# A change to a kernel

A Trainium2 kernel in Tile. Each change is traced through the code before it is run; then its result is given, and at the end why.

## The inputs

From the reference program:

~~~python
D_MODEL = 1024
BATCH = 1
SEQ = 1024
DEPTH = 2
HEAD_DIM = 64
N_HEADS = D_MODEL // HEAD_DIM
D_FF = 4 * D_MODEL
DECAY_LORA = 64
AAA_LORA = 64
GATE_LORA = 160
N_SHIFT_MIX = 6
BLOCK_Q = 128
N_A_LAYERS = DEPTH // 2
N_B_LAYERS = DEPTH - N_A_LAYERS
NORM_EPS = 1e-6
GN_EPS = 64e-5
kernel_name = "rwkv7_fox_yoco_hybrid"
_drawn_inputs = setup_inputs
def setup_inputs(seed: int = 0) -> dict:
    key = jax.random.key(seed)
    ks = iter(jax.random.split(key, 40))
    D, H, N, F = D_MODEL, N_HEADS, HEAD_DIM, D_FF
    nA, nB = N_A_LAYERS, N_B_LAYERS
    nrm = lambda shape, s: s * jax.random.normal(next(ks), shape, jnp.float32)
    gain = lambda shape: 1.0 + nrm(shape, 0.05)
    decay_base = jnp.linspace(-6.5, -1.5, D, dtype=jnp.float32)
    inp = {}
    inp["x"] = jax.random.normal(next(ks), (BATCH, SEQ, D), jnp.float32)
    inp["rwkv_norm_g"] = gain((nA, D))
    inp["rwkv_mu"] = jax.random.uniform(next(ks), (nA, N_SHIFT_MIX, D), jnp.float32)
    inp["rwkv_w_rkv"] = nrm((nA, 3, D, D), D ** -0.5)
    inp["rwkv_w0"] = decay_base[None] + nrm((nA, D), 0.1)
    inp["rwkv_w1"] = nrm((nA, D, DECAY_LORA), D ** -0.5)
    inp["rwkv_w2"] = nrm((nA, DECAY_LORA, D), 0.1 * DECAY_LORA ** -0.5)
    inp["rwkv_a0"] = nrm((nA, D), 0.1)
    inp["rwkv_a1"] = nrm((nA, D, AAA_LORA), D ** -0.5)
    inp["rwkv_a2"] = nrm((nA, AAA_LORA, D), 0.1 * AAA_LORA ** -0.5)
    inp["rwkv_g1"] = nrm((nA, D, GATE_LORA), D ** -0.5)
    inp["rwkv_g2"] = nrm((nA, GATE_LORA, D), GATE_LORA ** -0.5)
    inp["rwkv_k_k"] = 0.85 + nrm((nA, D), 0.05)
    inp["rwkv_k_a"] = 1.0 + nrm((nA, D), 0.05)
    inp["rwkv_r_k"] = nrm((nA, H, N), 0.1)
    inp["rwkv_lnx_w"] = gain((nA, D))
    inp["rwkv_lnx_b"] = nrm((nA, D), 0.02)
    inp["rwkv_w_o"] = nrm((nA, D, D), 0.5 * D ** -0.5)
    inp["kv_norm_g"] = gain((D,))
    inp["kv_w"] = nrm((D, 2 * D + H), D ** -0.5)
    inp["kv_f_bias"] = jax.random.uniform(next(ks), (H,), jnp.float32, 0.5, 3.0)
    inp["k_norm_g"] = gain((H, N))
    inp["attn_norm_g"] = gain((nB, D))
    inp["attn_w_q"] = nrm((nB, D, D), D ** -0.5)
    inp["q_norm_g"] = gain((nB, H, N))
    inp["attn_w_o"] = nrm((nB, D, D), 0.5 * D ** -0.5)
    inp["mlp_norm_g"] = gain((DEPTH, D))
    inp["mlp_w_in"] = nrm((DEPTH, D, F), D ** -0.5)
    inp["mlp_w_out"] = nrm((DEPTH, F, D), 0.5 * F ** -0.5)
    return inp
def setup_inputs(seed=0):
    import zlib
    import numpy as np
    out = dict(_drawn_inputs(seed))
    spreads = {}
    factors = {'rwkv_w1': 8.0,
     'rwkv_w2': 8.0,
     'rwkv_a0': 4.564,
     'rwkv_a1': 4.69,
     'rwkv_a2': 4.699,
     'rwkv_k_k': 4.335,
     'rwkv_k_a': 3.537,
     'rwkv_lnx_w': 4.108,
     'rwkv_lnx_b': 8.0,
     'kv_norm_g': 4.897,
     'k_norm_g': 8.0,
     'attn_norm_g': 8.0,
     'q_norm_g': 8.0}
    for name, (base, spread) in spreads.items():
        noise = np.random.default_rng([zlib.crc32(name.encode()), seed]).standard_normal(out[name].shape)
        drawn = base * np.exp(spread * noise) if base else spread * noise
        out[name] = __import__('jax').numpy.asarray(drawn.astype(out[name].dtype))
    for name, factor in factors.items():
        out[name] = (out[name] * factor).astype(out[name].dtype)
    return out
~~~

## The kernel

This version passes the check below. Parts that the changes do not touch are left out, as marked.

~~~python
import math
from contextlib import ExitStack, nullcontext
import concourse.bass as bass
import concourse.tile as tile
from concourse import mybir
from concourse.masks import make_identity
F32 = mybir.dt.float32
F32R = mybir.dt.float32r
AF = mybir.ActivationFunctionType
ALU = mybir.AluOpType
AX = mybir.AxisListType
PSUM = bass.MemoryType.PSUM
DRAM = bass.MemoryType.DRAM
P = 128
T = 1024
D = 1024
H = 16
N = 64
NK = D // P
C = 64
NCH = T // C
HC = NCH // 2
F = 4096
# ... lines 24 to 31 left out
HALF = [slice(0, 64), slice(64, 128)]
# ... lines 33 to 50 left out
def copy_on(k, e, out, x):
    (k.nc.scalar.copy if e == "s" else engine(k, e).tensor_copy)(out, x)
def scale_on(k, e, out, x, col):
    if e == "s":
        k.nc.scalar.mul(out, x, col)
    else:
        engine(k, e).tensor_scalar(out, x, col, None, op0=ALU.mult)
# ... lines 58 to 74 left out
def load_cols(k, a, pool, ps, which):
    nc = k.nc
    if which == 0:
        k.col = {}
    vec = lambda ap: ap.rearrange("(c p) -> c p", p=P)
    heads = lambda ap: ap.rearrange("h (e f) -> (h e f)", f=1)
    groups = [[("rwkv_norm_g", vec(a["rwkv_norm_g"][0])),
               ([f"mu{j}" for j in range(6)], a["rwkv_mu"][0].rearrange("j (c p) -> (j c) p", p=P))],
              [("a0", vec(a["rwkv_a0"][0])), ("k_k", vec(a["rwkv_k_k"][0])),
               ("k_a", vec(a["rwkv_k_a"][0])), ("r_k", vec(heads(a["rwkv_r_k"][0]))),
               ("kv_norm_g", vec(a["kv_norm_g"])), ("attn_norm_g", vec(a["attn_norm_g"][0])),
               ("k_norm_g", vec(heads(a["k_norm_g"]))), ("q_norm_g", vec(heads(a["q_norm_g"][0]))),
               ("mlp_norm_g0", vec(a["mlp_norm_g"][0])), ("mlp_norm_g1", vec(a["mlp_norm_g"][1]))]]
    for g, group in list(enumerate(groups))[which:which + 1]:
# ... lines 89 to 99 left out
        for i, name in enumerate(names):
            k.col[name] = cols[:, 8 * i:8 * i + 8]
        if g == 0:
            for j in range(6):
                t1 = k.const.tile([P, NK], F32, name=f"c_mug{j}")
                nc.vector.tensor_tensor(t1, k.col[f"mu{j}"], k.col["rwkv_norm_g"], op=ALU.mult)
                t2 = k.const.tile([P, NK], F32, name=f"c_nmug{j}")
                nc.vector.tensor_tensor(t2, k.col["rwkv_norm_g"], t1, op=ALU.subtract)
                k.col[f"mug{j}"], k.col[f"nmug{j}"] = t1, t2
# ... lines 109 to 112 left out
    def derive(name, src, mul, add):
        t = k.const.tile([P, NK], F32, name="c_" + name)
        nc.vector.tensor_scalar(t, k.col[src], mul, add, op0=ALU.mult, op1=ALU.add)
        k.col[name] = t
    derive("k_a1", "k_a", -0.5, 1.0)
    derive("k_ah", "k_a", 0.5, 0.0)
    derive("k_kh", "k_k", 0.5, 0.0)
    derive("a0h", "a0", 0.5, 0.0)
    derive("q_norm_g8", "q_norm_g", 0.125, 0.0)
def rwkv_keep(k):
    cp, dr = k.const, k.dram
    k.sc = cp.tile([P, NK, NCH], F32, name="sc")
    k.ns2 = cp.tile([P, NK, NCH], F32, name="ns2")
    k.bon = cp.tile([P, NK, NCH], F32, name="bon")
    k.d_KR = dr.tile([NCH, P, NK, 2, C], F32, name="d_KR")
    k.d_BK = dr.tile([NCH, P, NK, 2, C], F32, name="d_BK")
    k.d_N = [dr.tile([P, HC, C], F32, name=f"d_N{i}") for i in range(2 * NK)]
    k.d_E = [dr.tile([P, HC, C + 1], F32, name=f"d_E{i}") for i in range(2 * NK)]
    k.d_T = dr.tile([NK * 64, 32, 32], F32, name="d_T")
    k.d_B = dr.tile([NK * 64, 32, 32], F32, name="d_B")
# ... lines 133 to 166 stand in the diff
    col = {n: a[:, p:p + 1] for n, a in k.col.items()}
    H3 = [P, HC, C]
    def tl(tag, **kw):
        return w.tile(H3, F32, tag=tag, name=tag, **kw)
# ... lines 171 to 180 stand in the diff
    nc.scalar.activation(Em, L, AF.Exp, scale=0.5 * EXPH)
    nc.scalar.dma_start(k.d_E[2 * p + hf], E)
    nc.gpsimd.tensor_copy(k.sc[:, p, cc], E[:, :, C])
    KK = pool.tile(H3, F32, tag="v", name="KK")
    BK = w.tile([P, HC, 2, C], F32, tag="BK", name="BK", bufs=2)
    sq = tl("sq", bufs=2)
    nc.scalar.activation(sq, kt, AF.Square, scale=col["k_k"])
    nc.vector.scalar_tensor_tensor(KK, kt, col["k_k"], E[:, :, 0:C], op0=ALU.mult, op1=ALU.mult)
    nc.sync.dma_start(k.d_KR[cc, :, p, 0].rearrange("c q t -> q c t"), KK)
    M, a1 = tl("M"), tl("a1")
    nc.vector.tensor_tensor(M, kt, Em, op=ALU.mult)
    nc.vector.tensor_scalar(a1, a, 1.0, col["k_kh"], op0=ALU.add, op1=ALU.mult)
    nc.vector.tensor_tensor(BK[:, :, 0, :], M, a1, op=ALU.mult)
    nc.scalar.activation(a, a, AF.Identity, scale=col["k_ah"], bias=col["k_a1"])
    nc.vector.tensor_tensor(BK[:, :, 1, :], M, a, op=ALU.mult)
    nc.sync.dma_start(k.d_BK[cc, 0:64, p].rearrange("c q b t -> q c b t"), BK[0:64])
# ... lines 197 to 212 stand in the diff
    E = pool.tile([P, HC, C + 1], F32, tag="o", name="Er", bufs=3)
    k.nc.sync.dma_start(E, k.d_E[2 * p + hf])
    kt = pool.tile([P, HC, C], F32, tag="v", name="kr")
    for h, hs in enumerate(HALF):
        k.nc.sync.dma_start(kt[hs], k.d_BK[cc, hs, p, 1 - h].rearrange("c q t -> q c t"))
    return E, kt
def receptance(k, p, hf, o, E, kt):
    nc = k.nc
    cc = slice(HC * hf, HC * hf + HC)
    r = o.rearrange("p (c t) -> p c t", t=C)
    E = E[:, :, 1:C + 1]
# ... lines 224 to 230 stand in the diff
    for u in range(8):
        for h in range(2):
            for d in range(2):
                s0 = u % 4 * 32 + (h * 2 + d) * HC
                q = 64 * h + 32 * d
                nc.sync.dma_start(Nb[s0:s0 + HC, u // 4],
                                  k.d_N[8 * b + u][q:q + 32, :, 32 * d:32 * d + 32].rearrange("i c t -> c i t"))
    ones = Tb.rearrange("p g t m -> p g (t m)")
    nc.gpsimd.memset(ones, 0.0)
    nc.gpsimd.memset(ones[:, :, 0:1024:33], 1.0)
    for j in range(31):
        n, m = 31 - j, j + 1
        S = [P, 2, n, m]
        nc.vector.tensor_tensor(Tm[:, :, 0:n, 0:m], Nb[:, :, j, j + 1:32].unsqueeze(3).broadcast_to(S),
                                Tb[:, :, j:j + 1, 0:m].broadcast_to(S), op=ALU.mult)
        nc.vector.tensor_tensor(Tb[:, :, j + 1:32, 0:m], Tb[:, :, j + 1:32, 0:m], Tm[:, :, 0:n, 0:m], op=ALU.add)
    for g in range(2):
        r0 = (2 * b + g) * P
        nc.vector.tensor_copy(Tm[:, g], Tb[:, g].rearrange("p t m -> p m t"))
        nc.sync.dma_start(k.d_T[r0:r0 + P], Tm[:, g])
        nc.sync.dma_start(k.d_B[r0:r0 + P], Tb[:, g])
def rec_pools(k, ctx, a):
    nc, tc = k.nc, k.tc
    k.rc = ctx.enter_context(tc.tile_pool(name="rc", bufs=1, reuse_waits="tile"))
    k.rw = ctx.enter_context(tc.tile_pool(name="rw", bufs=2, reuse_waits="tile"))
# ... lines 256 to 259 left out
    k.psA = ctx.enter_context(tc.tile_pool(name="rpA", bufs=3, space=PSUM, reuse_waits="tile"))
    k.KRB, k.TT = [], []
    for i in range(2):
        with tc.issue_after(k.gate_end.ins) if i else nullcontext():
            kr = k.rz.tile([P, 2, T], F32, tag=f"KRz{i}", name=f"KRz{i}")
            k.KRB.append([kr[:, j].rearrange("p (c b t) -> p c b t", b=2, t=C) for j in range(2)])
            tt = k.rc.tile([P, NK, 2, C], F32, name=f"TT{i}")
            nc.gpsimd.memset(tt, 0.0)
            k.TT.append(tt)
    k.mask = k.rc.tile([P, 4, 2, C], F32, name="mask")
    nc.gpsimd.memset(k.mask, 1.0)
    for half in range(2):
        for kr in range(2):
            m = k.mask[half * 64:half * 64 + 64, :, kr, :]
            nc.gpsimd.affine_select(out=m, in_=m, pattern=[[0, 4], [1, C]], compare_op=ALU.is_ge,
                                    fill=0.0, base=(0 if kr else -1), channel_multiplier=-1)
    k.lnw = k.rc.tile([P, NK, C], F32, name="lnw")
    k.lnb = k.rc.tile([P, NK, C], F32, name="lnb")
    for t, ap in ((k.lnw, a["rwkv_lnx_w"][0]), (k.lnb, a["rwkv_lnx_b"][0])):
        v = ap.rearrange("(p h v) -> h p v", h=2, v=C)
        for h in range(2):
            nc.sync.dma_start(t[64 * h:64 * h + 64], v[h:h + 1].broadcast_to([64, NK, C]))
# ... lines 282 to 284 left out
    def matmul(self, *args, **kw):
        return self.tc.keep_in_program_order(self.tc.nc.tensor.matmul(*args, **kw))
    def transpose(self, *args):
        return self.tc.keep_in_program_order(self.tc.nc.tensor.transpose(*args))
QUART = [slice(0, 32), slice(64, 96)]
def rec_values(k, c):
# ... lines 291 to 293 left out
    for h in range(2):
        nc.sync.dma_start(Z[HALF[1 - h], :, h], v[h])
        if c == 0:
            nc.gpsimd.memset(Z[HALF[h], :, h], 0.0)
    return Z
def rec_load(k, c):
    nc, w = k.nc, k.rw
    (KR, BK), TT = k.KRB[c % 2], k.TT[c % 2]
    B11 = k.rc.tile([P, NK, 32], F32, tag="B11", name="B11")
    BT2 = k.rc.tile([P, NK, 32], F32, tag="BT2", name="BT2")
    nc.sync.dma_start(KR, k.d_KR[c])
    nc.sync.dma_start(BK, k.d_BK[c])
    AE = w.tile([P, NK, 2, 2, C], F32, tag="AE", name="AE")
    BKt = w.tile([P, NK, P], F32, tag="BKt", name="BKt")
    return dict(c=c, KR=KR, TT=TT, BK=BK, B11=B11, BT2=BT2, AE=AE, BKt=BKt)
def rec_load_blocks(k, s):
    nc, c, TT, B11, BT2 = k.nc, *(s[n] for n in ("c", "TT", "B11", "BT2"))
# ... lines 311 to 317 stand in the diff
        nc.sync.dma_start(BT2[QUART[h]], dT[r1[h]])
    for h in range(2):
        for d, r in ((0, r0[h]), (1, r1[h])):
            q = 64 * h + 32 * d
            nc.sync.dma_start(TT[q:q + 32, :, h, 32 * d:32 * d + 32], dT[r])
    for q in QUART:
        nc.gpsimd.tensor_tensor(B11[q], B11[q], k.ns2[q, :, c:c + 1].broadcast_to([32, NK, 32]), op=ALU.mult)
def rec_blocks(k, s, p4):
    aps = [k.psA.tile([P, 4, 2, C], F32, tag="psA", name="ap") for _ in HALF]
    for j in range(4):
        for ap, hs in zip(aps, HALF):
            k.pe.matmul(ap[:, j], s["BK"][hs, 4 * p4 + j], s["KR"][hs, 4 * p4 + j], start=True, stop=True)
    for h, ap in enumerate(aps):
        k.nc.vector.tensor_tensor(s["AE"][:, 4 * p4:4 * p4 + 4, h], ap, k.mask, op=ALU.mult)
def rec_turn(k, s, p4):
    tp = k.psA.tile([P, 4, P], F32, tag="psA", name="tp")
    for j in range(4):
        k.pe.transpose(tp[:, j], s["BK"][:, 4 * p4 + j].rearrange("p b t -> p (b t)"), k.ident)
    k.nc.scalar.copy(s["BKt"][:, 4 * p4:4 * p4 + 4], tp)
def rec_corner(k, s):
# ... lines 338 to 340 left out
    op = k.psA.tile([P, NK, 32], F32, tag="psA", name="op")
# ... lines 342 to 344 left out
    for q in QUART:
        nc.scalar.copy(O1[q], op[q])
    if c:
        for i, eng in enumerate((nc.vector, nc.gpsimd)):
            for h, hs in enumerate(HALF):
                sc = k.sc[hs, :, c - 1:c].broadcast_to([64, NK, C])
                eng.tensor_tensor((AE[hs, :, h, 0], KR[hs, :, 1])[i], KR[hs, :, i], sc, op=ALU.mult)
def rec_corner2(k, s):
    op2 = k.psA.tile([P, NK, 32], F32, tag="psA", name="op2")
# ... lines 354 to 356 left out
    for h, q in enumerate(QUART):
        k.nc.scalar.copy(s["TT"][q, :, h, 32:64], op2[q])
def rec_solve(k, s, Z):
    nc, c = k.nc, s["c"]
    pp = k.psC.tile([P, NK, C], F32, tag="psC", name="pp")
    for p in range(NK):
        for h, hs in enumerate(HALF):
            k.pe.matmul(pp[hs, p], s["AE"][:, p, h, 0, :], Z[:, p, h, :], start=True, stop=True)
    Ps = k.rw.tile([P, NK, C], F32, tag="Ps", name="Ps")
    nc.scalar.copy(Ps, pp)
    yp = s["yp"] = k.psY.tile([P, NK, C], F32, tag="psY", name="yp")
    if c:
        for p in range(NK):
            for h, hs in enumerate(HALF):
                k.pe.matmul(yp[hs, p], s["KR"][hs, p, 1, :], Z[hs, p, h, :], start=p == 0, stop=False)
    sa = k.psC.tile([P, NK, C], F32, tag="psC", name="sa")
    for p in range(NK):
        for h, hs in enumerate(HALF):
            k.pe.matmul(sa[hs, p], s["TT"][:, p, h, :], Ps[:, p], start=True, stop=True)
    for h, hs in enumerate(HALF):
        nc.vector.tensor_tensor(Z[hs, :, h], sa[hs], k.ns2[hs, :, c:c + 1].broadcast_to([64, NK, C]), op=ALU.mult)
def rec_state(k, s, Z, Zn, St):
    nc, c = k.nc, s["c"]
    u = k.psC.tile([P, NK, C], F32, tag="psC", name="u")
    for p in range(NK):
        for h, hs in enumerate(HALF):
            k.pe.matmul(u[hs, p], s["BKt"][:, p, hs], Z[:, p, h, :], start=True, stop=True)
    for h, hs in enumerate(HALF):
        if St is None:
            nc.vector.tensor_copy(Zn[hs, :, h], u[hs])
        else:
            nc.vector.tensor_tensor(Zn[hs, :, h], u[hs], St[hs], op=ALU.add)
    if c == NCH - 2:
        return None
    Sn = k.rw.tile([P, NK, C], F32, tag="St", name="St")
    for h, hs in enumerate(HALF):
        nc.gpsimd.tensor_tensor(Sn[hs], Zn[hs, :, h], k.sc[hs, :, c:c + 1].broadcast_to([64, NK, C]), op=ALU.mult)
    return Sn
def rec_out(k, s, Z):
    c = s["c"]
    for p in range(NK):
        for h, hs in enumerate(HALF):
            k.pe.matmul(s["yp"][hs, p], s["AE"][:, p, h, 1, :], Z[:, p, h, :], start=c == 0 and p == 0,
                        stop=p == NK - 1)
def rec_norm(k, s):
# ... lines 402 to 412 left out
    nc.vector.tensor_tensor(Y, yp, m.unsqueeze(2).broadcast_to(S3), op=ALU.subtract)
    sq = w1.tile(S3, F32, tag="ysq", name="ysq")
    nc.scalar.activation(sq, Y, AF.Square)
    var = w.tile([P, NK], F32, tag="var", name="var")
    nc.vector.tensor_reduce(var, sq, axis=AX.X, op=ALU.add)
    rs = w.tile([P, NK], F32, tag="rsd", name="rsd")
    rsqrt_small(k, w, rs, var, 1.0 / C, 64e-5)
    nc.vector.tensor_tensor(Y, Y, rs.unsqueeze(2).broadcast_to(S3), op=ALU.mult)
# ... lines 421 to 430 left out
    zp = k.psA.tile([P, NK, C], F32, tag="psA", name="zp")
    for p in range(NK):
        for h, hs in enumerate(HALF):
# ... lines 434 to 438 left out
def stage_recurrence(k, a, tile_of, gates):
    nc, tc = k.nc, k.tc
    with ExitStack() as ctx:
# ... lines 442 to 479 left out
        def gate(s):
            c = s["c"]
            if c % 2 == 0:
                zs.append([k.rw.tile([P, NK, P], F32R, tag=t, name=t) for t in ("zh", "zl")])
# ... lines 484 to 488 left out
        hooks, loads = 0, []
# ... lines 490 to 560 left out
        raw = first_half(k, xt, k.col["mlp_norm_g0"], "spss", "vsvssvss", k.rz, lambda i: [hn[i]],
                         lambda: k.psA.tile([P, 512], F32, tag="psA", name="tp"))
# ... lines 563 to 625 left out
    for kt in range(NK):
# ... lines 627 to 633 left out
def proj_pairs(k, ps, xs, w, emit, lo_eng):
# ... lines 635 to 640 left out
    for g in range(G):
        pcs, nxt = nxt, pieces(g + 1) if g + 1 < G else None
        o = [[ps.tile([P, 512], F32, tag="mm", name="mm") for _ in range(2)] for _ in range(2)]
        for i, e in [(i, e) for i in range(NK) for e in range(2)] if g in (0, G - 1) else \
                [(i, e) for e in range(2) for i in range(NK)]:
            hi, lo = pcs[i // 4]
            es = slice(e * P, e * P + P)
            for wt, part in ((hi, 0), (hi, 1), (lo, 0)):
                for half in range(2):
                    nc.tensor.matmul(o[e][half], wt[:, i % 4, es], xs[i][part][:, 512 * half:512 * half + 512],
                                     start=i == 0 and wt is hi and part == 0, stop=i == NK - 1 and wt is lo)
            if i == NK - 1:
                emit(2 * g + e, o[e])
def proj_tokens(k, ps, xs, w, emit, lo_eng):
    wv = w.rearrange("(k p) e -> p k e", p=P)
    for g in range(w.shape[1] // 256):
        pcs = [load_w(k, wv[:, 4 * q:4 * q + 4, 256 * g:256 * g + 256], [P, 4, 256], lo_eng=lo_eng) for q in range(2)]
        for b in range(T // 256):
            o = ps.tile([P, 2, 256], F32, tag="mm", name="mm")
            for j in range(2):
                ts = slice((2 * b + j) * P, (2 * b + j + 1) * P)
                for i in range(NK):
                    (xh, xl), (wh, wl) = xs[i], (t[:, i % 4] for t in pcs[i // 4])
# ... lines 664 to 666 left out
            emit(g, b, o)
def mix_input(k, a, hT, ps, early):
    nc, tc = k.nc, k.tc
    with tc.tile_pool(name="a_x", bufs=8, reuse_waits="tile") as xp, \
            tc.tile_pool(name="a_s", bufs=3, reuse_waits="tile") as sp:
        hts = []
        for i in range(NK):
# ... lines 674 to 682 left out
            hts.append(x)
# ... lines 684 to 686 left out
            if i % 4 == 3:
                t0 = 1 + 128 * (i - 3)
                for kt in range(NK):
                    tp = ps.tile([P, 512], F32, tag="mm", name="tp")
                    for j in range(4):
                        nc.tensor.transpose(tp[:, j * P:j * P + P], hts[i - 3 + j][:, kt * P:kt * P + P], k.ident)
                    if kt % 2:
                        nc.vector.tensor_copy(hT[kt][:, t0:t0 + 512], tp)
                    else:
                        nc.scalar.copy(hT[kt][:, t0:t0 + 512], tp)
        load_cols(k, a, sp, ps, 1)
def stage_mix(k, a, right):
    nc, tc = k.nc, k.tc
    rwkv_keep(k)
    with ExitStack() as ctx, ExitStack() as prep:
        hp = ctx.enter_context(tc.tile_pool(name="a_h", bufs=1, reuse_waits="tile"))
# ... lines 703 to 706 left out
        tp_ = ctx.enter_context(tc.tile_pool(name="a_t", bufs=2, reuse_waits="tile"))
        ps = ctx.enter_context(tc.tile_pool(name="a_ps", bufs=4, space=PSUM, reuse_waits="tile"))
        k.psA = ctx.enter_context(tc.tile_pool(name="psA", bufs=3, space=PSUM, reuse_waits="tile"))
        k.psB = ctx.enter_context(tc.tile_pool(name="psB", bufs=1, space=PSUM, reuse_waits="tile"))
        wr = a["rwkv_w_rkv"][0]
        lw = []
        mix_input(k, a, hT, ps, lambda: lw.extend(lora_weights(k, a, tp_)))
        def mix(j):
            res = []
            mu, mu1 = k.col[f"mug{j}"], k.col[f"nmug{j}"]
            with tc.high_priority(offset=PRIO):
                for i in range(NK):
                    t = tp_.tile([P, T], F32, tag="t", name="t")
                    nc.scalar.mul(t, hT[i][:, 1:T + 1], mu1[:, i:i + 1])
                    nc.vector.scalar_tensor_tensor(t, hT[i][:, 0:T], mu[:, i:i + 1], t, op0=ALU.mult, op1=ALU.add)
                    res.append(split(k, mp, t, [P, T], nc.scalar, nc.vector))
            return res
        lp = prep.enter_context(tc.tile_pool(name="a_l", bufs=1, reuse_waits="tile"))
        lora = lora_in(k, a, hT, ps, lp, lw, tp_)
        xk = mix(2)
        prep_pools(k, prep, a, lp)
        live = []
        def tick():
            if live:
                with tc.high_priority(offset=PRIO):
                    next(live.pop(0), None)
        def emit_k(e, o):
            kt = tp_.tile([P, T], F32, tag="o", name="kt", bufs=3)
            for hf in range(2):
                nc.scalar.copy(kt[:, 512 * hf:512 * hf + 512], o[hf])
            if e % 2 == 0:
                lora_w(k, lora, e // 2)
            for hf in range(2):
                tick()
                u = prep_unit(k, e, hf, tp_, kt, lora)
                next(u)
                live.append(u)
        proj_pairs(k, ps, xk, wr[1], emit_k, nc.vector)
        xr = mix(0)
        while live:
# ... lines 747 to 754 stand in the diff
                for hf in range(2):
                    receptance(k, e, hf, o[hf], *loads.pop(0))
                    if e + 1 < NK:
                        loads.append(prep_receptance(k, e + 1, hf, tp_))
            if e == 1:
                prep_inverse(k, 0)
        proj_pairs(k, ps, xr, wr[0], emit_r, nc.gpsimd)
        prep_inverse(k, 1)
        xv = mix(3)
        def emit_v(g, b, o):
            tv = tp_.tile([P, 2, 256], F32, tag="v", name="tv")
            nc.scalar.copy(tv, o)
            nc.scalar.dma_start(k.d_v[256 * b:256 * b + 256, 256 * g:256 * g + 256].rearrange("(j t) e -> t j e", t=P), tv)
        proj_tokens(k, ps, xv, wr[2], emit_v, nc.gpsimd)
        prep.close()
        tile_of = right()
        with tc.high_priority(offset=GP):
            weights = gate_weights(k, a, tile_of)
        xg = mix(5)
        with tc.high_priority(offset=GP):
            return gate(k, weights, xg, ps, tp_, tile_of)
def lora_weights(k, a, tp_):
    nc = k.nc
    raw = tp_.tile([P, NK, P], F32, tag="t", name="l_raw")
    W = [tp_.tile([P, NK, P], F32, tag="o", name=f"l_w{i}", bufs=3) for i in range(2)]
    for i, (src, j) in enumerate(((a["rwkv_w1"][0], 1), (a["rwkv_a1"][0], 4))):
        s = slice(64 * i, 64 * i + 64)
        nc.sync.dma_start(raw[:, :, s], src.rearrange("(k p) e -> p k e", p=P))
        for w, n in zip(W, (f"nmug{j}", f"mug{j}")):
            nc.gpsimd.tensor_tensor(w[:, :, s], raw[:, :, s], k.col[n].unsqueeze(2).broadcast_to([P, NK, 64]),
                                    op=ALU.mult)
    return W
def lora_in(k, a, hT, ps, lp, W, tp_):
    nc = k.nc
    z1 = tp_.tile([P, T], F32, tag="t", name="z1")
    ZW, ZB, ZA = (lp.tile([P, T], F32R, name=n) for n in ("ZW", "ZB", "ZA"))
    ones = tp_.tile([P, T], F32, tag="t", name="l_one")
    nc.gpsimd.memset(ones[64:128], 1.0)
    nc.scalar.copy(ZB[64:128], ones[64:128])
    for half in range(2):
        s = slice(512 * half, 512 * half + 512)
# ... lines 796 to 802 left out
        nc.scalar.copy(ZW[0:64, s], z1[0:64, s])
        nc.scalar.copy(ZA[64:128, s], z1[64:128, s])
# ... lines 805 to 807 left out
    raw = tp_.tile([P, D], F32, tag="o", name="l_rw", bufs=3)
# ... lines 809 to 811 left out
    bias = tp_.tile([P, D], F32, tag="o", name="l_rb", bufs=3)
# ... lines 813 to 819 left out
    raw = tp_.tile([P, D], F32, tag="o", name="l_ra", bufs=3)
# ... lines 821 to 823 left out
    split(k, None, raw, None, nc.vector, nc.vector, dst=(ah, al))
    return (ZW, ZB, wh, wl), (ZA, ah, al)
def lora_w(k, lora, g):
    nc = k.nc
    ZW, ZB, wh, wl = lora[0]
    fs = slice(256 * g, 256 * g + 256)
    k.th = []
    for b in range(4):
        o = k.psA.tile([P, 2, 256], F32, tag="psA", name="lw_ps")
        for j in range(2):
            ts = slice(P * (2 * b + j), P * (2 * b + j) + P)
            nc.tensor.matmul(o[:, j], ZW[:, ts], wh[:, fs], start=j == 0, stop=False)
# ... lines 836 to 841 stand in the diff
    ZA, ah, al = lora[1]
    fs, s = slice(p * P, p * P + P), slice(512 * hf, 512 * hf + 512)
    o = k.psA.tile([P, 512], F32, tag="psA", name="la_ps")
    nc.tensor.matmul(o, ah[:, fs], ZA[:, s], start=True, stop=False)
    nc.tensor.matmul(o, al[:, fs], ZA[:, s], start=False, stop=True)
    t = k.pw.tile([P, HC, C], F32, tag="a", name="a", bufs=2)
    nc.scalar.activation(flat(t), o, AF.Tanh, scale=0.5, bias=k.col["a0h"][:, p:p + 1])
    return t
def gate_weights(k, a, tile_of):
    nc = k.nc
    g1v = a["rwkv_g1"][0].rearrange("(k p) e -> p k e", p=P)
# ... lines 853 to 855 left out
    raws = [k.wp.tile([P, 1024], F32, tag="raw", name="raw", bufs=2) for _ in range(2)]
    nc.sync.dma_start(raws[0], g2v[0:P])
    split(k, None, raws[0], None, nc.scalar, nc.gpsimd, dst=(gh, gl))
    for q in range(3):
        nc.sync.dma_start(raws[1][32 * q:32 * q + 32], g2v[P:P + 32])
    nc.scalar.copy(g3[0:96], raws[1][0:96])
    nc.gpsimd.tensor_tensor(g3[64:96], raws[1][64:96], g3[64:96].bitcast(F32), op=ALU.subtract)
    return ws, gh, gl, g3
def gate(k, weights, xg, ps, tp_, tile_of):
    nc, pin = k.nc, k.tc.keep_in_program_order
    ws, gh, gl, g3 = weights
    hi0, hi1, lo = (tile_of(i, F32R) for i in range(5, 8))
    hi = [hi0, hi1]
    for half in range(2):
        s = slice(512 * half, 512 * half + 512)
        os_ = [ps.tile([P, 512], F32, tag="mm", name="mm") for _ in range(2)]
        for i in range(NK):
            xh, xl = cols_of(xg[i], s)
            for (wh, wl), o, m in zip(ws, os_, (128, 32)):
                for q, (w, x) in enumerate(((wh, xh), (wl, xh), (wh, xl))):
                    k.pe.matmul(o[0:m], w[:, i], x, start=i == 0 and q == 0, stop=i == NK - 1 and q == 2)
        for e, m in ((0, 128), (1, 32)):
            o = os_[e]
            t = tp_.tile([P, 512], F32, tag="v", name="sg")
            pin(nc.scalar.activation(t[0:m], o[0:m], AF.Tanh, scale=0.5))
            nc.vector.tensor_scalar(t[0:m], t[0:m], 0.5, 0.5, op0=ALU.mult, op1=ALU.add)
            nc.scalar.copy(hi[e][0:m, s], t[0:m])
            if e == 0:
                nc.vector.tensor_tensor(lo[:, s], t, hi[0][:, s].bitcast(F32), op=ALU.subtract)
            else:
                k.gate_end = nc.vector.tensor_tensor(hi[1][32:64, s], t[0:32], hi[1][0:32, s].bitcast(F32),
                                                     op=ALU.subtract)
                nc.scalar.copy(hi[1][64:96, s], t[0:32])
    pin(nc.scalar.preload_act_table_set("natural_log_exp_and_others"))
    def steps():
        for half in range(2):
            s = slice(512 * half, 512 * half + 512)
            for e in range(NK):
                es = slice(e * P, e * P + P)
# ... lines 895 to 902 left out
                nc.scalar.copy(t[:, e % 2], o)
                if e % 2:
                    nc.sync.dma_start(k.d_g[(e - 1) * P:(e + 1) * P, s].rearrange("(b p) t -> p b t", p=P), t)
                yield e % 2
    return steps()
SEVEN = [("A11", "B11"), ("A12", "B21"), ("S2", "T2"), ("S1", "T1"), ("S3", "T3"), ("A22", "T4"), ("S4", "B22")]
def operand_pools(k, ctx, names):
    return {n: ctx.enter_context(k.tc.tile_pool(name="x" + n, bufs=1, reuse_waits="tile")) for n in names.split()}
class Operands:
    def __init__(self, k, pools, gcol, raw, n0, r):
        self.k, self.pools, self.gcol, self.raw, self.n0, self.r, self.X = k, pools, gcol, raw, n0, r, {}
    def tile(self, name, part, dt=F32):
        return self.pools[name].tile([P, NK // 2, 512], dt, tag=part, name=f"x{part}{name}")
    def __getitem__(self, name):
        return [(self.X[name][0][:, i], self.X[name][1][:, i]) for i in range(NK // 2)]
    def split(self, name, src, step, place=None):
        k, nc = self.k, self.k.nc
        h, l = self.X[name] = [self.tile(place or name, part, F32R) for part in "hl"]
        for i in range(0, NK // 2, step):
            t = slice(i, i + step)
            nc.scalar.copy(h[:, t], src[:, t])
            nc.vector.tensor_tensor(l[:, t], src[:, t], h[:, t].bitcast(F32), op=ALU.subtract)
    def minus(self, dst, x, y, step=2):
        for i in range(0, NK // 2, step):
            t = slice(i, i + step)
            self.k.nc.vector.tensor_tensor(dst[:, t], x[:, t], y[:, t], op=ALU.subtract)
# ... lines 929 to 931 left out
    def second(self, xt, ps_tile):
# ... lines 933 to 935 left out
        def emit(kt, half, tp):
            x = raw[("B12", "B22")[kt // 4]][:, kt % 4]
            if self.gcol is None:
                copy_on(self.k, self.r[kt], x, tp)
            else:
                scale_on(self.k, self.r[kt], x, tp, self.gcol[:, kt:kt + 1])
        norm_T(self.k, ps_tile, xt, emit, lambda i: [t[:, i - 4] for t in n], self.n0, 1)
# ... lines 943 to 956 left out
def first_half(k, xt, gcol, n0, r, pool, hn, ps_tile):
    raw = {b: pool.tile([P, NK // 2, 512], F32, tag=f"KRz{i}", name="raw") for i, b in enumerate(("B11", "B21"))}
    def emit(kt, half, tp):
        x = raw[("B11", "B21")[kt // 4]][:, kt % 4]
        if gcol is None:
            copy_on(k, r[kt], x, tp)
        else:
            scale_on(k, r[kt], x, tp, gcol[:, kt:kt + 1])
# ... lines 965 to 968 left out
def mlp_in(k, a, l, xt, row, z, raw):
    nc, tc, ps = k.nc, k.tc, k.ps
    with ExitStack() as ctx:
        def pool(name):
            return ctx.enter_context(tc.tile_pool(name=name, bufs=2, reuse_waits="tile"))
# ... lines 974 to 995 left out
        def add(dst, x, o):
            nc.vector.tensor_tensor(dst, x, o, op=ALU.add)
# ... lines 998 to 1000 left out
        def finish(pr, H1, H2):
            C11, C12, C21, C22 = H1[:, T1], H1[:, T2], H2[:, T1], H2[:, T2]
            sums = hp.tile([P, 3, 512], F32, tag="sums", name="sums")
# ... lines 1004 to 1007 left out
            def rest():
                nc.vector.tensor_tensor(S4, C21, S2, op=ALU.subtract)
                dst = k.d_H[pr // 2][:, :, pr % 2]
# ... lines 1011 to 1014 left out
        def products(pr):
            A = load(pr)
# ... lines 1017 to 1073 left out
        A = [load(pr) for pr in range(2)]
# ... lines 1075 to 1080 left out
            k.last_row(hp.tile([P, 3, 512], F32, tag="sums", name="sums").rearrange("p a b -> p (a b)")[:, :D], hp)
# ... lines 1082 to 1100 left out
def mlp_out(k, a, l, xt, row, out, norm, mid=None):
# ... lines 1102 to 1108 left out
    with ExitStack() as ctx:
# ... lines 1110 to 1123 left out
        def right(name, q):
            r0 = 256 * q + F // 2 * (name[1] == "2")
# ... lines 1126 to 1136 left out
        for names in (("A11", "A12"), ("S2", "S1"), ("S3", "S4"), ("A22",)):
            banks = {an: [ps.tile([P, 512], F32, tag="mm", name="mm") for _ in range(4)] for an in names}
            for q in range(KP):
                L = {an: left(an, q) for an in names}
# ... lines 1141 to 1199 left out
    split(k, None, raw, None, nc.vector, nc.vector, dst=(S[:, :, 0:H], S[:, :, 32:32 + H]))
    z = pool.tile([P, T], F32, tag="C", name="z", bufs=3)[:H]
    e_ = pool.tile([P, T], F32, tag="C", name="e_", bufs=3)[:H]
# ... lines 1203 to 1227 left out
    cs = pool.tile([P, T], F32, tag="C", name="cs", bufs=3)[:H]
    nc.vector.tensor_tensor_scan(cs, e_, z, 0.0, op0=ALU.mult, op1=ALU.add)
    nc.sync.dma_start(k.d_c, cs)
def proj_seven(k, ps, p1, pool, w_tile, tick, X, w, gain, emit, number):
    nc = k.nc
    A = {}
# ... lines 1234 to 1242 left out
        engine(k, e).tensor_tensor(A[dst], A[x], A[y], op=op)
# ... lines 1244 to 1268 left out
        C = None if an in ("A11", "S1", "S2") else pool().tile([P, 2, 512], F32, tag="C", name="C", bufs=3)
# ... lines 1270 to 1284 left out
def stage_qkv(k, a, xt, xs, raw):
    nc, tc, ps = k.nc, k.tc, k.ps
    with ExitStack() as ctx:
# ... lines 1288 to 1299 left out
        def heads_T(dst, gcol, f0):
            def emit(fh, th, Cb):
                ss = sp.tile([P, 2, 8], F32, tag="hss", name="hss")
                o3 = [Cb[:, b].rearrange("p (h n) -> p h n", n=N) for b in range(2)]
                for b in range(2):
                    sq = pool.tile([P, 8, N], F32, tag="hsq", name="hsq", bufs=1)
                    nc.scalar.activation(sq, o3[b], AF.Square)
                    nc.vector.tensor_reduce(ss[:, b], sq, axis=AX.X, op=ALU.add)
                rs = sp.tile([P, 2, 8], F32, tag="hrs", name="hrs")
                rsqrt_small(k, sp, rs, ss, 1.0 / N, 1e-6)
                for b in range(2):
                    nc.vector.tensor_tensor(o3[b], o3[b], rs[:, b].unsqueeze(2).broadcast_to([P, 8, N]), op=ALU.mult)
                def turn():
                    for j in range(2):
                        tp = ps.tile([P, 512], F32, tag="mm", name="tp")
                        for q in range(4):
                            c0 = 256 * (q % 2) + j * P
                            k.pe.transpose(tp[:, q * P:q * P + P], Cb[:, q // 2, c0:c0 + P], k.ident)
                        f = f0 + 256 * fh + j * P
                        t = pool.tile([P, 512], F32, tag="ht", name="ht")
                        nc.scalar.mul(t, tp, gcol[:, f // P:f // P + 1])
                        nc.sync.dma_start(dst[f:f + P, 512 * th:512 * th + 512], t)
                later.append([3, turn])
            return emit
        def tokens(dst, f0):
            def emit(fh, th, Cb):
                f = f0 + 256 * fh
                nc.sync.dma_start(dst[512 * th:512 * th + 512, f:f + 256].rearrange("(t p) e -> p t e", p=P),
                                  Cb.rearrange("p b (t e) -> p (b t) e", e=256))
# ... lines 1329 to 1339 left out
        w, gain, emit = jobs.pop(0)
# ... lines 1341 to 1362 left out
            C = [pool.tile([P, 2, 512], F32, tag="C", name="C", bufs=3) for _ in range(2)]
# ... lines 1364 to 1372 left out
        sp = ctx.enter_context(tc.tile_pool(name="q_s", bufs=3, reuse_waits="tile"))
# ... lines 1374 to 1388 left out
def stage_attention(k, a, op):
    nc, tc = k.nc, k.tc
    A, B = [], []
    wo = op.tile([P, D], F32, name="aw")
    nc.sync.dma_start(wo, a["attn_w_o"][0][0:P, :])
    with ExitStack() as ctx:
        lp = ctx.enter_context(tc.tile_pool(name="t_l", bufs=4, reuse_waits="tile"))
# ... lines 1396 to 1399 left out
        sp = ctx.enter_context(tc.tile_pool(name="t_s", bufs=6, reuse_waits="tile"))
# ... lines 1401 to 1461 left out
        def normalise(p, o_sb, SM, q):
            nc.vector.reciprocal(SM, SM)
            if p < NK - 1:
                tp = ps_t.tile([P, 4, P], F32, tag="tp", name="smT")[:, 0]
                te.transpose(tp[0:16], SM.rearrange("p j b -> p (j b)"), k.ident)
                row = sp.tile([16, P], F32, tag="row", name="row", bufs=2)
# ... lines 1468 to 1476 left out
            else:
                W = bp.tile([P, NK, 2, 64], F32, tag="b", name="W")
                nc.vector.tensor_copy(W, SM.rearrange("p j b -> p b j").unsqueeze(3).broadcast_to([P, NK, 2, 64]))
                A.append([op.tile([P, T], F32R, name=f"{x}a{p}") for x in ("hi", "lo")])
                for h in range(2):
                    hs = slice(512 * h, 512 * h + 512)
# ... lines 1483 to 1534 left out
        for _ in first:
# ... lines 1536 to 1605 left out
def trunk(ctx, tc, a, out):
# ... lines 1607 to 1623 left out
    def psum(stack):
        k.ps = stack.enter_context(tc.tile_pool(name="ps", bufs=8, space=PSUM, reuse_waits="tile"))
    def blocks(i):
        return k.rz.tile([P, 2, T], F32, tag=f"KRz{i}", name="z")
    with ExitStack() as xs, ExitStack() as c2:
        def right():
            xp = xs.enter_context(tc.tile_pool(name="xr", bufs=1, side="right", reuse_waits="tile"))
# ... lines 1631 to 1633 left out
        k.rz = c2.enter_context(tc.tile_pool(name="rz", bufs=1, reuse_waits="tile"))
        xt, raw = stage_recurrence(k, a, k.right, steps)
        psum(c2)
        row = lambda i: k.right(i, F32)
# ... lines 1638 to 1642 left out
    with ExitStack() as c2:
        with tc.tile_pool(name="oT", bufs=1, side="right", reuse_waits="tile") as op:
            o = stage_attention(k, a, op)
            xp = c2.enter_context(tc.tile_pool(name="xl", bufs=1, reuse_waits="tile"))
            row = lambda i: xp.tile([P, D], F32, tag=f"xt{i}", name=f"xt{i}")
            xt = [row(i) for i in range(NK)]
            psum(c2)
            k.rz = c2.enter_context(tc.tile_pool(name="rz1", bufs=1, reuse_waits="tile"))
# ... lines 1651 to 1677 left out
~~~

## The check

Each version is built for the chip and then run in the instruction-level simulator with its race detector on. The run must end, and the outputs must be finite and agree with the reference within bounds. A version can fail by a data race, a semaphore race, a deadlock, NaN or inf, wrong values, a read of memory that it has not written, or a refusal by the build. The simulator fills memory that was never written with NaN and refuses most reads of bytes that still belong to an earlier tile. Tile gives a tile its slot at its first write; tiles of one tag take their slots in the order in which the code first writes them, while other ready work may be reordered; a deadlock over slots is found when the kernel is built.

## Change 1, to the kernel above

~~~diff
--- before.py
+++ after.py
@@ -133,34 +133,30 @@
 def prep_pools(k, prep, a, lp):
     nc, tc = k.nc, k.tc
     w = k.pw = prep.enter_context(tc.tile_pool(name="pw", bufs=1, reuse_waits="tile"))
-    k.one = w.tile([P, 1], F32, name="one")
-    nc.vector.memset(k.one, 1.0)
+    head_mask(k, w)
     k.tri = w.tile([P, 2, C], F32, name="tri")
     nc.gpsimd.memset(k.tri, 0.0)
     for c, hs in enumerate(HALF):
         nc.gpsimd.memset(k.tri[hs, c], 1.0)
         nc.gpsimd.affine_select(out=k.tri[hs, c], in_=k.tri[hs, c], pattern=[[1, C]], compare_op=ALU.is_ge, fill=0.0,
                                 base=0, channel_multiplier=-1)
-    row = w.tile([1, C], F32, name="row")
-    k.count = w.tile([1, C], F32R, name="count")
-    k.ones = w.tile([1, P], F32R, name="ones")
-    nc.vector.memset(row, 1.0)
-    for j in range(2):
-        nc.vector.tensor_copy(k.ones[:, C * j:C * j + C], row)
-    nc.vector.tensor_tensor_scan(row, k.ones[:, 0:C].bitcast(F32), k.ones[:, 0:C].bitcast(F32), 0.0, op0=ALU.mult,
-                                 op1=ALU.add)
-    nc.vector.tensor_copy(k.count, row)
     k.E = [w.tile([P, HC, C + 1], F32, name=f"E{i}") for i in range(2)]
     for E in k.E:
         nc.vector.memset(E[:, :, 0:1], 1.0)
 def flat(t):
     return t.rearrange("p c t -> p (c t)")
-def head_sums(k, x):
-    sums = k.psB.tile([P, HC], F32, tag="psB", name="sums")
-    for c in range(HC):
-        for hs in HALF:
-            k.nc.tensor.matmul(sums[hs, c:c + 1], x[hs, c], k.one[hs], start=True, stop=True)
-    return sums
+def head_mask(k, pool):
+    k.heads = pool.tile([P, 2], F32, name="heads")
+    k.nc.gpsimd.memset(k.heads, 0.0)
+    for h, hs in enumerate(HALF):
+        k.nc.gpsimd.memset(k.heads[hs, h:h + 1], 1.0)
+def head_sums(k, x, emit):
+    sums = k.psB.tile([P, HC // 2, 2], F32, tag="psB", name="sums")
+    for c in range(HC // 2):
+        k.nc.tensor.matmul(sums[:, c], flat(x[:, 2 * c:2 * c + 2]), k.heads, start=True, stop=True)
+    for h, hs in enumerate(HALF):
+        for c in range(2):
+            emit(hs, slice(c, HC, 2), sums[HALF[c], :, h])
 def prep_unit(k, p, hf, pool, kt, lora):
     nc, w = k.nc, k.pw
     cc = slice(HC * hf, HC * hf + HC)
@@ -171,10 +167,9 @@
     a = lora_a(k, lora, p, hf)
     kt = kt[:, 512 * hf:512 * hf + 512].rearrange("p (c t) -> p c t", t=C)
     L = k.psA.tile(H3, F32, tag="psA", name="L")
-    nc.tensor.matmul(L, k.ones, k.count.unsqueeze(1).broadcast_to([1, HC, C]), start=True, stop=False)
     for i in range(4):
         nc.tensor.matmul(flat(L[:, 2 * i:2 * i + 2]), k.th[2 * hf + i // 2][:, i % 2, P * (p % 2):P * (p % 2) + P],
-                         flat(k.tri), start=False, stop=i == 3)
+                         flat(k.tri), start=True, stop=True)
     E = k.E[hf]
     nc.scalar.activation(E[:, :, 1:C + 1], L, AF.Exp, scale=-0.5 * EXPH)
     Em = tl("Em")
@@ -197,16 +192,19 @@
     for b in range(2):
         nc.sync.dma_start(k.d_BK[cc, 64:128, p, b].rearrange("c q t -> q c t"), BK[64:128, :, 1 - b])
     yield
-    sums = head_sums(k, sq)
     ns = k.ns2[:, p, cc]
-    nc.vector.tensor_scalar(ns, sums, 1e-24, -1.0, op0=ALU.max, op1=ALU.mult)
+    head_sums(k, sq, lambda hs, c, x: nc.vector.tensor_scalar(ns[hs, c], x, 1e-24, -1.0, op0=ALU.max, op1=ALU.mult))
     nc.vector.reciprocal(ns, ns)
+    nt = w.tile([P, HC], F32, tag="nt", name="nt", bufs=2)
+    nc.vector.tensor_copy(nt[:, 0::2], ns[:, 0::2])
+    for h, hs in enumerate(HALF):
+        nc.vector.tensor_copy(nt[hs, 1::2], ns[HALF[1 - h], 1::2])
     N_ = tl("sq", bufs=2)
     np_ = k.psA.tile([P, HC, C], F32, tag="psA", name="np_")
     for c in range(HC):
-        for hs in HALF:
-            nc.tensor.matmul(np_[hs, c], BK[hs, c, 0], KK[hs, c], start=True, stop=True)
-    nc.vector.tensor_tensor(N_, np_, ns.unsqueeze(2).broadcast_to(H3), op=ALU.mult)
+        for h, hs in enumerate(HALF):
+            nc.tensor.matmul(np_[HALF[h ^ c % 2], c], BK[hs, c, 0], KK[hs, c], start=True, stop=True)
+    nc.vector.tensor_tensor(N_, np_, nt.unsqueeze(2).broadcast_to(H3), op=ALU.mult)
     nc.sync.dma_start(k.d_N[2 * p + hf], N_)
 def prep_receptance(k, p, hf, pool):
     cc = slice(HC * hf, HC * hf + HC)
@@ -224,7 +222,8 @@
     nc.vector.tensor_tensor(E, r, E, op=ALU.mult)
     nc.vector.scalar_tensor_tensor(kt, E, k.col["r_k"][:, p:p + 1], kt, op0=ALU.mult, op1=ALU.mult)
     nc.sync.dma_start(k.d_KR[cc, :, p, 1].rearrange("c q t -> q c t"), E)
-    nc.scalar.copy(k.bon[:, p, cc], head_sums(k, kt))
+    bon = k.bon[:, p, cc]
+    head_sums(k, kt, lambda hs, c, x: nc.scalar.copy(bon[hs, c], x))
 def prep_inverse(k, b):
     nc = k.nc
     Nb, Tb, Tm = (k.pi.tile([P, 2, 32, 32], F32, tag=n, name=n) for n in ("Nb", "Tb", "Tm"))
@@ -311,7 +310,7 @@
     hf, c8 = c // HC, c % HC
     dT = k.d_T.rearrange("(p r) m t -> r m p t", r=64)
     dB = k.d_B.rearrange("(p r) t m -> r t p m", r=64)
-    r0, r1 = ([hf * 32 + (2 * h + d) * HC + c8 for h in range(2)] for d in range(2))
+    r0, r1 = ([hf * 32 + (2 * (h ^ c % 2) + d) * HC + c8 for h in range(2)] for d in range(2))
     for h in range(2):
         nc.sync.dma_start(B11[QUART[h]], dB[r0[h]])
     for h in range(2):
@@ -747,8 +746,7 @@
             tick()
         prep.close()
         k.pi = prep.enter_context(tc.tile_pool(name="pi", bufs=1, reuse_waits="tile"))
-        k.one = k.pi.tile([P, 1], F32, name="one")
-        nc.vector.memset(k.one, 1.0)
+        head_mask(k, k.pi)
         loads = [prep_receptance(k, 0, hf, tp_) for hf in range(2)]
         def emit_r(e, o):
             with tc.high_priority(offset=PRIO):
@@ -836,6 +834,7 @@
             nc.tensor.matmul(o[:, j], ZB[:, ts], wl[:, fs], start=False, stop=j == 1)
         t = k.pw.tile([P, 2, 256], F32, tag=f"th{b}", name=f"th{b}")
         nc.scalar.activation(t, o, AF.Tanh, scale=0.5)
+        nc.scalar.add(t, t, 1.0)
         k.th.append(t)
 def lora_a(k, lora, p, hf):
     nc = k.nc
~~~

### Trace

1. The hunks in order.
- `prep_pools`: `k.one`, `row`, `k.count`, `k.ones` go; `head_mask` makes `k.heads` [128, 2] in pool `pw`.
- `head_sums`: `sums` (tag `psB`, bufs 1) becomes [128, 4, 2]; four matmuls, four `emit` calls.
- `prep_unit`, tile `L` (tag `psA`): the count matmul goes; the four others get `start=True, stop=True`.
- `prep_unit` after `yield`: `ns` filled by `emit`; new tile `nt` [128, 8], bufs 2; `np_` written at `HALF[h ^ c % 2]`.
- `receptance`: `bon` filled by `emit` on ScalarE.
- `rec_load_blocks`: `r0`, `r1` take `h ^ c % 2`.
- `stage_mix`: `head_mask(k, k.pi)`.
- `lora_w`: `nc.scalar.add(t, t, 1.0)` after the Tanh.

2. Is `L` unchanged? The old scan computed state = 1·state + 1, so `count[t]` = t+1, added on every partition and chunk. The mask `k.tri[hs, c]` keeps t − row ≥ 0, which is t+1 ones per column within the chunk's half and zero in the other half. Summing (th+1) against it gives cumsum(th) + t+1, the old value. The printed reader of `k.th` is this matmul; line 836, in the diff context, is the second `o` matmul.

3. Do four `start=True` matmuls in one bank spoil each other? `L` is 8·64·4 = 2048 bytes, one bank. Trip i writes columns 128i to 128i+127 on all 128 partitions: i=0 gives 0–127, i=2 gives 256–383, i=3 gives 384–511. The Trainium skill, "PSUM — Partial Sum Buffer", states that the first-matmul flag clears status bits and leaves data, so it harms only a later accumulating matmul. None follows, and all 512 columns are written before the Exp reads.

4. Is the new add legal and ordered? `t` is a float32 SBUF tile, in and out, on ScalarE, with a constant. It follows the Tanh on the same engine and the same tile, a read-after-write that Tile tracks, and the `L` matmuls then depend on it. An add of a constant is among this engine's listed operations, and a table load, if needed, is placed by the build. How the builder supplies the constant 1.0 is not printed, and the verdict does not rest on it.

5. `k.heads`: `memset(k.heads, 0.0)` writes all 8 bytes per partition, then column 0 on partitions 0–63 and column 1 on 64–127 become 1. The three GpSimd writes overlap only within the same partitions. `prep_pools` runs before any `prep_unit`. In `stage_mix`, the `while live` loop traces the remaining units before `prep.close()`, and the second `head_mask` precedes `emit_r`, so no call uses the mask of the closed pool. No printed line still names `k.one`, `k.ones` or `k.count`.

6. `head_sums` by hand. The stationary operand `flat(x[:, 2c:2c+2])` is [128, 128], column m = 64j + t for chunk 2c+j; `sq` and the receptance `kt` are whole [128, 8, 64] tiles, so the two chunks are contiguous. The output is `sums[m, c, h]` = sum over the partitions of head h of x[·, 2c+j, t]. The old output was `sums[64h + t, chunk]`. `emit(hs, slice(c, 8, 2), sums[HALF[c], :, h])` puts entry i into chunk c+2i: h=0, c=0 takes partitions 0–63 to chunks 0,2,4,6 of head 0; h=1, c=0 takes partitions 0–63, column 1, to partitions 64–127; h=1, c=1 takes 64–127 to chunks 1,3,5,7. Both sides are [64, 4]. The four calls cover every element of `ns` before `reciprocal`, and every element of `bon`. Both heads' partitions of x are written in full, so zero weights meet finite values.

7. Are the shifted partitions legal? Two of the four emits read from start partition 0 and write at 64, or the reverse. Each has one tensor input. The Trainium skill, "VectorE: DVE Perf Modes", lists the back end's start-partition refusal for SBUF inputs of two-input instructions, and describes an output quadrant differing as a held instruction; these instructions have a single input. The kernel's `nc.scalar.copy(hi[1][64:96, s], t[0:32])` shows the ScalarE form. All four emits of one call sit on one engine, so no two engines read the `psB` bank together, and the next `sums` waits for the release of the single slot.

8. `nt`: the first copy writes even columns on 128 partitions; the two others write odd columns, `nt[0:64]` from `ns[64:128]` and `nt[64:128]` from `ns[0:64]`. Could the two-port mode corrupt them? That hazard needs output overlapping input, and `nt` and `k.ns2` are separate tiles. The tile lives only inside the part after `yield`, so two slots suffice.

9. `np_`: `%` binds tighter than `^`, so the index is h ^ (c % 2). c=0: head 0 to 0–63, head 1 to 64–127. c=1: head 0 to 64–127, head 1 to 0–63. c=7 as c=1. All sixteen blocks are written once. Scaling: at odd c, partitions 0–63 hold head 1 and `nt[0:64, c]` holds head 1's `ns`, row t against token t. The match is right, and the multiply has one PSUM and one SBUF input.

10. Do two row tiles now meet in one bank and quadrant? Row tile comes from the operand partitions, column tile from the output. Before, row tile 0 wrote only partitions 0–63 and row tile 64 only 64–127. Now, in issue order: (c0,h0) row 0 to 0–63; (c0,h1) row 64 to 64–127; (c1,h0) row 0 to 64–127; (c1,h1) row 64 to 0–63; (c2,h0) row 0 to 0–63. `np_` is 2048 bytes, one bank. So the adjacent pair (c0,h1), (c1,h0) writes quadrants 2–3 of one bank from different row tiles, 64 columns each, and this recurs at every chunk boundary up to (c6,h1), (c7,h0). The Trainium skill, "PSUM — Partial Sum Buffer", states that such writes collide even though matmuls start and finish in order, that disjoint columns do not help, and that software must synchronise them. Tile gives two TensorE instructions queue order only, so no dependency adds a wait. `rec_blocks` keeps one PSUM tile per half; this loop does not. This is a bank conflict, first met in the unit p=0, hf=0.

11. The reader of the swap. `prep_inverse` places partition block h of `d_N[8b+u]`, u = 2(p%4)+hf, at `d_T` row (2b + u//4)·128 + (u%4)·32 + (2h+d)·8 + c8, which is p·64 + hf·32 + (2h+d)·8 + c8. For odd chunks block h holds head 1−h. Since HC = 8, c % 2 equals c8 % 2. c=0, h=0: r0=0, r1=8. c=1, h=0: r0=17, r1=25, block 1, head 0. c=15, h=1: r0=39, r1=47, block 0, head 1. The indices agree; `k.ns2` stays unswapped for the recurrence.

12. Weighing. Values, first writes, slots and operands close in steps 2 to 9 and 11; SBUF growth is a few bytes. The one open fault is step 10: unsynchronised TensorE writes from different row tiles into the same bank and quadrants of `np_`, present in every unit on every schedule, since the matmuls first write one tile back to back. The forecast is a data race of the PSUM bank kind.

Verdict before the run: it fails with a data race (chance of passing: 30 in 100).

### Result

The version failed with a data race.

~~~text
PsumBankConflict: PSUM bank conflict (core 0): PE WRITE(np__809) and the earlier PE WRITE(np__809) both use PSUM bank 4, partitions 64-95, and nothing orders them: the earlier instruction is PE instruction #238 and engine PE is only synchronized with PE instructions through #218. PSUM collision: two Tensor Engine matmuls from different row tiles (stationary operands at SBUF partitions 64 and 0, tiling mode 64x64) write the same PSUM bank quadrant (partitions 64-127 and 64-127) without ordering. The PE array runs different row tiles of one tiling mode concurrently; on trn2 this is NRT error 1004 (PSUM_COLLISION) at 4 or more fp32 columns per matmul and silently wrong sums at 1-2 columns.
Prior Instruction I-811 :  PE Matmult out=[dt.float32@np__809_set+32768:[[512, 64], [1, 64]]] in=[dt.float32@KK_778_set+32768:[[512, 64], [1, 64]], dt.float32@BK_779_set+65536:[[1024, 64], [1, 64]]] start_tensor_calc=True stop_tensor_calc=True tile_size=(64, 64) tile_position=(64, 64) 
Current Instruction I-812 :  PE Matmult out=[dt.float32@np__809_set+32832:[[512, 64], [1, 64]]] in=[dt.float32@KK_778_set+64:[[512, 64], [1, 64]], dt.float32@BK_779_set+128:[[1024, 64], [1, 64]]] start_tensor_calc=True stop_tensor_calc=True tile_size=(64, 64) tile_position=(0, 64) 
~~~

## Trying a fix

Step 10 found this fault: np__809 is its one-bank `np_`; I-811 and I-812 are (c0,h1) and (c1,h0), stationary operands at partitions 64 and 0, both writing 64-127. The repair gives each head its own `np_` bank and keeps the swap.

~~~diff
--- before.py
+++ after.py
@@ -201,9 +201,13 @@
         nc.vector.tensor_copy(nt[hs, 1::2], ns[HALF[1 - h], 1::2])
     N_ = tl("sq", bufs=2)
-    np_ = k.psA.tile([P, HC, C], F32, tag="psA", name="np_")
+    np_ = [k.psA.tile([P, HC // 2, C], F32, tag="psA", name="np_") for _ in HALF]
     for c in range(HC):
         for h, hs in enumerate(HALF):
-            nc.tensor.matmul(np_[HALF[h ^ c % 2], c], BK[hs, c, 0], KK[hs, c], start=True, stop=True)
-    nc.vector.tensor_tensor(N_, np_, nt.unsqueeze(2).broadcast_to(H3), op=ALU.mult)
+            nc.tensor.matmul(np_[h][HALF[h ^ c % 2], c // 2], BK[hs, c, 0], KK[hs, c], start=True, stop=True)
+    for h, ap in enumerate(np_):
+        for b in range(2):
+            hs = HALF[h ^ b]
+            nc.vector.tensor_tensor(N_[hs, b::2], ap[hs], nt[hs, b::2].unsqueeze(2).broadcast_to([64, HC // 2, C]),
+                                    op=ALU.mult)
     nc.sync.dma_start(k.d_N[2 * p + hf], N_)
 def prep_receptance(k, p, hf, pool):
~~~

Row tile 0 now writes only `np_[0]` and row tile 64 only `np_[1]`, which are live together and so hold different banks. Four multiplies cover both halves and both chunk parities of `N_`, in the layout that `rec_load_blocks` reads. Two of the three `psA` slots are held at once, with no further slot needed before their release, so a deadlock is unlikely. What remains is a wrong value or a later fault that the stop at I-812 hid. Chance of passing: 86 in 100.

The patched version passed the check.

The run confirms the cure: each row tile writes its own bank, and the swap and the row indices in `rec_load_blocks` stay, with values inside the check's bounds; the patched version was not run on a chip. No extra order is put between the matmuls. The patch gives up the single multiply for four and holds a second `psA` slot. The other printed hunks put no second row tile into a bank.

## Why change 1 failed

The rule stands in the Trainium skill, "PSUM — Partial Sum Buffer": TensorE writes from different row tiles of one tiling mode into one bank and quadrant need software synchronisation. Before the change the output was `np_[hs, c]`, so each row tile kept to its own quadrants and the shared bank was safe.

A chip would be harmed too: that page reports error 1004 from 4 fp32 columns per matmul, and these write 64.

The trace in hindsight. Steps 9 and 10 decide the case and hold: the values of `np_` match, and its writes collide. In step 12, "SBUF growth is a few bytes" holds only for pool `pi`, where `heads` takes 8 bytes per partition in place of 4. Before padding, pool `pw` shrinks: `one`, `row`, `count` and `ones` free 4 + 256 + 256 + 512 bytes per partition, while `heads` and the two `nt` slots add 8 + 64. The message settles that the build accepted the constant in step 4 and the shifted partitions in step 7; step 4 had left the builder's handling open. The patched version keeps the `L` rewrite, the added 1.0, the head mask and the swap of steps 2 to 9 and 11, and its pass bears out their values together, none of them alone. The claim "first met in the unit p=0, hf=0" is likely; the message does not name the unit.

To carry over. When a change moves a matmul's output partitions away from its operands' partitions, list row tile, bank and quadrant for each matmul in the loop. Two matmuls from different row tiles of one tiling mode that write one bank and quadrant must be ordered by a wait or an explicit drain, or be kept apart, for example in separate PSUM tiles, even at disjoint columns.
